# A change to a kernel

A Trainium2 kernel in raw Bass. Each change is traced through the code before it is run; then its result is given, and at the end why.

## The inputs

From the reference program:

~~~python
D_MODEL = 1024
BATCH = 1
SEQ = 256
DEPTH = 2
DEC_BATCH = 1
DEC_SEQ = 64
PAST_LEN = 512
CHUNK = 64
QBLOCK = 128
HEAD_DIM = 64
GROUP_WIDTH = D_MODEL // 4
N_GH = GROUP_WIDTH // HEAD_DIM
RMS_EPS = 1e-6
ROPE_THETA = 10000.0
LRU_WIDTH = GROUP_WIDTH
LRU_BLOCKS = N_GH
LRU_BLOCK = LRU_WIDTH // LRU_BLOCKS
CONV_W = 4
LRU_C = 8.0
MLA_HEADS = N_GH
MLA_Q_RANK = GROUP_WIDTH
MLA_KV_RANK = GROUP_WIDTH // 2
MLA_NOPE = HEAD_DIM
MLA_ROPE = HEAD_DIM // 2
MLA_V = HEAD_DIM
RET_HEADS = N_GH
RET_DK = HEAD_DIM
RET_DV = HEAD_DIM
MLSTM_HEADS = N_GH
MLSTM_DK = HEAD_DIM
MLSTM_DV = HEAD_DIM
FFN_HIDDEN = -(-8 * D_MODEL // (3 * 256)) * 256
IN_SIZES = (LRU_WIDTH, LRU_WIDTH,
            MLA_Q_RANK, MLA_KV_RANK, MLA_ROPE,
            RET_HEADS * RET_DK, RET_HEADS * RET_DK, RET_HEADS * RET_DV, RET_HEADS * RET_DV,
            MLSTM_HEADS * MLSTM_DK, MLSTM_HEADS * MLSTM_DK, MLSTM_HEADS * MLSTM_DV, MLSTM_HEADS * MLSTM_DV,
            2 * MLSTM_HEADS)
~~~

The reference program's inputs, by name, type and shape:

~~~text
x_prompt: float32 [1, 256, 1024]
x_sample: float32 [1, 64, 1024]
cache_mla_ckv: float32 [2, 1, 512, 128]
cache_mla_krope: float32 [2, 1, 512, 32]
state_lru_h: float32 [2, 1, 256]
state_lru_conv: float32 [2, 1, 3, 256]
state_ret: float32 [2, 1, 4, 64, 64]
state_mlstm_C: float32 [2, 1, 4, 64, 64]
state_mlstm_n: float32 [2, 1, 4, 64]
state_mlstm_m: float32 [2, 1, 4]
norm_mix: float32 [2, 1024]
w_in: float32 [2, 1024, 2984]
lru_conv_w: float32 [2, 4, 256]
lru_conv_b: float32 [2, 256]
lru_wa: float32 [2, 4, 64, 64]
lru_ba: float32 [2, 256]
lru_wx: float32 [2, 4, 64, 64]
lru_bx: float32 [2, 256]
lru_lambda: float32 [2, 256]
mla_q_norm: float32 [2, 256]
mla_wq_b: float32 [2, 256, 384]
mla_qn_norm: float32 [2, 64]
mla_qr_norm: float32 [2, 32]
mla_kv_norm: float32 [2, 128]
mla_kr_norm: float32 [2, 32]
mla_wkv_b: float32 [2, 128, 512]
mla_kn_norm: float32 [2, 64]
mlstm_b_if: float32 [2, 8]
out_norm: float32 [2, 1024]
w_out: float32 [2, 1024, 1024]
norm_ffn: float32 [2, 1024]
w_gu: float32 [2, 1024, 5632]
w_down: float32 [2, 2816, 1024]
~~~

## The kernel

This version passes the check below. Parts that the changes do not touch are left out, as marked.

~~~python
from contextlib import ExitStack
import numpy as np
import concourse.bass as bass
from concourse import mybir
ALU = mybir.AluOpType
ACT = mybir.ActivationFunctionType
AX = mybir.AxisListType
F32 = mybir.dt.float32
P = 128
D = 1024
KT = D // P
SEQ, DEC, PAST = 256, 64, 512
DEPTH = 2
T = SEQ + DEC
TP = 384
NT = TP // P
G = 256
H, HD = 4, 64
ROPE = 32
QR = G
KVR = 128
QD = HD + ROPE
# ... lines 23 to 31 left out
PAST_TILES = (3, 5, 6, 4)
# ... lines 33 to 93 left out
NROWS = _n
NGAIN = DEPTH * KT
# ... lines 96 to 159 left out
def build(nc, I, O):
    with ExitStack() as ctx:
        def sb(name, shape):
            return ctx.enter_context(nc.sbuf_tensor(name, shape, F32))
        sems = {}
        def sem(name):
            if name not in sems:
                sems[name] = ctx.enter_context(nc.semaphore(name))
            return sems[name]
# ... lines 169 to 171 left out
        def C(name, rows=P):
            a, n = cat[name]
            return cst[0:rows, a:a + n]
        ident = C("ident")
        xT = sb("xT", [P, KT, T])
        hT = sb("hT", [P, KT, TP])
        mixT = sb("mixT", [P, KT, T])
        rstd = sb("rstd", [P, T])
        cols = sb("cols", [P, NROWS])
        bcn = sb("bcn", [P, DEPTH, KVR + 2 * ROPE])
# ... lines 182 to 189 left out
        pckv = sb("pckv", [P, 4, KVR])
        pkr = sb("pkr", [P, DEPTH, 4, ROPE])
# ... lines 192 to 197 left out
        one_c = sb("one_c", [P, 1])
# ... lines 199 to 203 left out
        yout = hT[:, :, :].rearrange("p k n -> p (k n)").rearrange("p (t n) -> p t n", t=NT)
# ... lines 205 to 218 left out
        qtm = take(NT * H * QD).rearrange("p (t h e) -> p t h e", t=NT, h=H)
        ckvn = take(NT * KVR).rearrange("p (t n) -> p t n", t=NT)
        krn = take(NT * ROPE).rearrange("p (t n) -> p t n", t=NT)
        krr = take(NT * ROPE).rearrange("p (t n) -> p t n", t=NT)
        small = take(192)
        bstart = b
        qlT = view(bstart, 2 * TP).rearrange("p (k n) -> p k n", k=2)
        qls = view(bstart + 2 * TP, 2 * TP).rearrange("p (k n) -> p k n", k=2)
# ... lines 227 to 269 left out
        ytm = part(NT, H, HD)
        ybm = part(NT, H, HD)
        sums = work[:, 0:MSLOTS * 3 * 512].rearrange("p (m s k n) -> p m s k n", m=MSLOTS, s=3, k=4)
# ... lines 273 to 278 stand in the diff
        rows = gate[0:NROWS, 0, 0:P]
        cin = ytm[:, :, :, :].rearrange("p t h e -> p (t h e)")[:, 0:DEPTH * 256].rearrange("p (l k a d) -> p l k a d", l=DEPTH, k=2, a=2)
        yst = sb("yst", [P, 6, NT * H])
# ... lines 282 to 284 left out
        lfr = raw[0:H, 2, :]
# ... lines 286 to 295 left out
        ps = ctx.enter_context(nc.psum_tensor("ps", [P, 8, 512], F32))
        flat = ps[:, :, :].rearrange("p b n -> p (b n)")
        def col(name, i, rows_=P):
            return cols[0:rows_, ROWS[name] + i:ROWS[name] + i + 1]
# ... lines 300 to 307 left out
        before = {}
# ... lines 309 to 315 left out
        def wait_filled(eng, use, l):
            k = banks[use][0]
            eng.wait_ge(filled[k], l * nfill[k] + order[use])
        def claim(pe, use, l):
            for prev in before[use]:
                if prev is not None:
# ... lines 322 to 326 left out
                else:
                    top = max(banks[use])
                    pe.wait_ge(sem("x_turned"), top + 1)
                    if 0 in banks[use]:
                        pe.wait_ge(sem("cols_ready"), 1)
        def bank(use, a, n, rows_=P):
            base = banks[use][0] * 512
            return flat[0:rows_, base + a:base + a + n]
        made = {}
        per = {}
        def need(eng, name, l, n, k=None):
            assert per.setdefault(name, n) == n, name
            eng.wait_ge(sem(name), l * n + (n if k is None else k))
        def stepper(eng, chain):
            def step(ins, name=None, bank_read=None):
                if bank_read is not None:
                    use, l = bank_read
                    k = banks[use][0]
                    ins.then_inc(read[k], 1)
                    eng.wait_ge(read[k], l * nfill[k] + order[use])
                    return
                k = name or chain
                made[k] = made.get(k, 0) + 1
                ins.then_inc(sem(k), 1)
                eng.wait_ge(sem(k), made[k])
# ... lines 352 to 369 left out
        def row(name, n, src):
            SMALL.append((rows[r[name]:r[name] + n, 0:src.shape[-1]], src))
        row("norm_mix", DEPTH * KT, I["norm_mix"].rearrange("l (k p) -> (l k) p", p=P))
# ... lines 373 to 379 left out
        row("q_norm", DEPTH * 2, I["mla_q_norm"].rearrange("l (k p) -> (l k) p", p=P))
# ... lines 381 to 483 left out
        def _(pool):
# ... lines 485 to 516 left out
            for l in range(DEPTH):
                if l == 0:
# ... lines 519 to 522 left out
                    wait_chunk(pool, "ql", 0)
# ... lines 524 to 614 left out
        def _(pe):
            mm = nc.tensor.matmul
# ... lines 617 to 619 left out
            for _ in range(WARM):
                mm(ps[:, 7, 0:P], dmx[:, 0:P], dmx[:, 0:P], start=True, stop=True)
            pe.wait_ge(sem("x_cleared"), 1)
            def turn_x(ks):
                pe.wait_ge(sem(f"x_loaded{ks[0] // (KT // 2)}"), 64 if ks[0] == 0 else 48)
                for k in ks:
                    for t in range(NT):
                        ins = nc.tensor.transpose(ps[:, k, t * P:(t + 1) * P], xtm[:, t, k * P:(k + 1) * P], ident)
# ... lines 628 to 635 stand in the diff
                    need(pe, "squared", 0, 2 * KT, k + 1)
                ins = mm(bank("ms1", 0, T), C("ones"), hT[:, k, 0:T], start=(k == 0), stop=(k == KT - 1))
            fill(ins, "ms1")
            def norm_sum(use, l):
                claim(pe, use, l)
                for n, k in enumerate((0, KT - 2, KT - 1)):
                    if k >= KT - 2:
                        need(pe, "squared", l, 2 * KT, k + 1)
                    else:
# ... lines 645 to 659 stand in the diff
                u = f"{which}t{p}"
                claim(pe, u, l)
                need(pe, "v_raw", l, 4, (0 if which == "mv" else 2) + p + 1)
                if which == "rv":
                    need(pe, "wt_pad", l, 1)
                for t in range(NT):
                    ins = nc.tensor.transpose(bank(u, t * P, P), wt[:, p, t * P:(t + 1) * P], ident)
                fill(ins, u)
            def key_tiles(use, l, ready, n):
                claim(pe, use, l)
                need(pe, ready, l, n)
                for t in range(NT):
                    for p in range(2):
                        ins = nc.tensor.transpose(bank(use, t * G + p * P, P), kf[:, p, t * P:(t + 1) * P], ident)
                fill(ins, use)
            def causal_scores(use, l, h):
                claim(pe, use, l)
                q, k = qh[:, h, :], kf[:, h // 2, :]
                mm(bank(use, 0, 256), k[:, 0:128], q[:, 0:256], start=True, stop=True)
                mm(bank(use, 256, 128), k[:, 128:256], q[:, 128:256], start=True, stop=True)
                fill(mm(bank(use, 448, 64), k[:, 256:384], q[:, 256:320], start=True, stop=True), use)
            def head_out(use, l, h, wready, e, state, cross, mlstm):
# ... lines 682 to 685 left out
                mm(o(0), w[:, 0:128], vaug[:, 0, h, 0:e], start=True, stop=True)
                mm(o(1), w[:, 128:256], vaug[:, 0, h, 0:e], start=True, stop=False)
                mm(o(1), w[:, 256:384], vaug[:, 1, h, 0:e], start=False, stop=True)
                mm(o(2), w[:, 448:576], vaug[:, 2, h, 0:e], start=True, stop=False)
                mm(o(2), cross, state, start=False, stop=True)
                for s, tiles in enumerate(((0, 1), (2,))):
                    for t in tiles:
# ... lines 693 to 695 left out
                        ins = mm(bank(use, 200 + 64 * s, 64, e), a, b_, start=(t == tiles[0]), stop=(t == tiles[-1]))
                fill(ins, use)
            def turn_out(use, l, src, ready):
                claim(pe, use, l)
                need(pe, ready, l, 1)
                for p in range(2):
                    for t in range(NT):
                        ins = nc.tensor.transpose(
                            bank(use, p * 512 + t * P, P),
                            src[:, t, 2 * p:2 * p + 2, :].rearrange("q a e -> q (a e)"), ident)
                fill(ins, use)
            def past_latents(l):
                claim(pe, "cpT", l)
                pe.wait_ge(sem("latents_loaded"), 48 + 80 * l)
                for a in range(4):
# ... lines 711 to 721 stand in the diff
                        lat = pastT[:, (i - 3) * P:(i - 2) * P] if i >= 3 else ckvT[:, i * P:(i + 1) * P]
                        fill(mm(bank(f"kv{i}", 0, 512), lat, wkvb[:, :], start=True, stop=True), f"kv{i}")
# ... lines 724 to 746 stand in the diff
                for t in range(NT):
                    for k in range(KT):
                        ins = mm(bank("kvr", t * 168, 168), hT[:, k, t * P:(t + 1) * P], w[:, k, :],
                                 start=(k == 0), stop=(k == KT - 1))
                fill(ins, "kvr")
                for p in range(2):
                    feature(f"mo{p}", l, "mo", p * P, P)
                if l == 0:
                    pe.wait_ge(sem("cin_loaded"), 16 * len(CIN))
                    wait_bank_read(pe, "ms1", l)
                    for ll in range(DEPTH):
                        for p in range(2):
                            ins = nc.tensor.transpose(ps[:, 3, (2 * ll + p) * P:(2 * ll + p + 1) * P],
                                                      cin[:, ll, p].rearrange("q a d -> q (a d)"), ident)
                    ins.then_inc(sem("rows_turned"), 1)
                for u, a in (("mig", 0), ("mfg", H)):
                    claim(pe, u, l)
                    need(pe, "mif_copied", l, 1)
                    for t in range(NT):
                        ins = nc.tensor.transpose(bank(u, t * P, P, H), mift[:, t, a:a + H], ident)
                    fill(ins, u)
                for p in range(2):
                    feature(f"mv{p}", l, "mv", p * P, P)
                claim(pe, "cnT", l)
                need(pe, "ckv_new", l, 1)
                for t in range(NT):
                    ins = nc.tensor.transpose(bank("cnT", t * P, P), ckvn[:, t, :], ident)
# ... lines 774 to 776 left out
                for t in range(NT):
                    ins = mm(bank("qms", t, 1), qls[:, 0, t * P:(t + 1) * P], C("ones")[:, 0:1], start=True, stop=True)
# ... lines 779 to 781 left out
                for t in range(NT):
                    claim(pe, f"qt{t}", l)
                    for p in range(2):
                        ins = mm(bank(f"qt{t}", 0, H * QD), qlT[:, p, t * P:(t + 1) * P], wqb[:, p, :],
# ... lines 786 to 791 left out
                for p in range(2):
                    feature(f"mq{p}", l, "mq", p * P, P)
                for p in range(2):
                    feature(f"mk{p}", l, "mk", p * P, P)
                need(pe, "ckvT", l, 1)
                latents_out(range(3))
# ... lines 798 to 801 left out
                for n, src in enumerate((r1, nm)):
                    for t in range(NT):
                        ins = nc.tensor.transpose(bank("rT", (n * NT + t) * H, H), src[:, t * P:(t + 1) * P],
                                                  ident[0:H, 0:H])
                fill(ins, "rT")
                claim(pe, "gx", l)
                mm(bank("gx", 0, H), C("ones", H), r3[:, DEC:DEC + H], start=True, stop=True)
                for p in range(2):
                    ins = mm(bank("gx", H + p * DEC, DEC), C("pairrow", H)[:, p * P:(p + 1) * P], r3[:, 0:DEC],
                             start=True, stop=True)
                fill(ins, "gx")
                feature("rq0", l, "rq", 0, P)
# ... lines 814 to 817 left out
                def turn_keys(h, what="kq"):
                    if "k" in what:
# ... lines 820 to 822 left out
                        for i in range(KTILES):
                            ins = nc.tensor.transpose(bank(u, i * P, P, QD), kb[:, i, h, :], ident)
                        fill(ins, u)
                    if "q" in what:
# ... lines 827 to 829 left out
                        for t in range(NT):
                            ins = nc.tensor.transpose(bank(u, t * P, P, QD), qtm[:, t, h, :], ident)
                        fill(ins, u)
                def value_part(p, ks):
                    u = f"rv{p}"
                    if ks[0] == 0:
# ... lines 836 to 838 left out
                    for k in ks:
                        ins = mm(bank(u, 0, T), w[:, k, p * P:(p + 1) * P], hT[:, k, 0:T], start=(k == 0), stop=(k == KT - 1),
                                 skip_group_check=True)
                    if ks[-1] == KT - 1:
                        fill(ins, u)
                d_scores(0)
                for h in range(H):
                    if h + 1 < H:
                        u, name, p = (("rq1", "rq", 1), ("rk0", "rk", 0), ("rk1", "rk", 1))[h]
                        feature(u, l, name, p * P, P)
# ... lines 849 to 1000 left out
                def hidden_units(j):
                    wait_chunk(pe, f"f{j}", l)
                    fa, fb, fc = f"fa{j}", f"fb{j}", f"fc{j}"
                    def raw_h(jj, t):
                        def right(k):
# ... lines 1006 to 1009 left out
                    def h_sum(n, made_n):
                        def right(k):
# ... lines 1012 to 1035 left out
                def turn_y(t, ks, b_, at, ready):
                    w = P if t < 2 else DEC
                    need(pe, "x_new", DEPTH - 1, 2 * KT, KT + ready)
                    for n, k in enumerate(ks):
                        ins = nc.tensor.transpose(ps[0:w, b_, at + n * P:at + (n + 1) * P], xT[:, k, t * P:t * P + w], ident)
                    ins.then_inc(sem("y_turned"), 1)
                for q in range(NQ):
# ... lines 1043 to 1049 left out
                    for r in range(3):
# ... lines 1051 to 1053 left out
                        def raw_a(jj, t, r=r, q=q):
                            def right(k):
# ... lines 1056 to 1058 left out
                            return right
                        def a_sum(n, r=r):
                            return lambda k: aT[:, 2 * (4 * r + k), HT:T] if n is None else a3[:, 4 * r + k, n, :]
# ... lines 1062 to 1087 left out
            def tail_product(r):
                w, n = quarters(f"y{NQ - 1}_{r}", DEPTH - 1)
                for k in range(n):
                    ins = mm(ps[:, 7, 0:HT], w[:, k, 1, 0, :], aT[:, 2 * (4 * r + k) + 1, 0:HT],
# ... lines 1092 to 1105 left out
        def _(act):
# ... lines 1107 to 1112 left out
            act.dma_start(*GAINS, allow_slow_non_contiguous=True).then_inc(sem("gain_rows"), 16)
# ... lines 1114 to 1117 left out
            def rsqrt_(l, dst, src, n, rows_=P, name=None, use=None, tmp=None):
                tmp = dst if tmp is None else tmp
                step(A(tmp, src, ACT.Ln, scale=1.0 / n, bias=eps_c[0:rows_, :]), bank_read=(use, l) if use else None)
                step(A(dst, tmp, ACT.Exp, scale=-0.5), name)
            def sigmoid(x, ones, name):
                step(A(x, x, ACT.Exp, scale=-1.0))
                step(A(x, x, ACT.Ln, bias=ones))
                step(A(x, x, ACT.Exp, scale=-1.0), name)
            def squares(l, which, tiles=range(KT)):
                for k in tiles:
                    if which == 0 and l == 0:
                        act.wait_ge(sem("x_turned"), k + 1)
                    elif which == 0:
                        need(act, "x_new", l - 1, 2 * KT, KT + k + 1)
# ... lines 1132 to 1137 stand in the diff
                wait_filled(act, use, l)
                rsqrt_(l, rstd[:, :], bank(use, 0, T), D, name="rstd", use=use)
            def past_copy(l):
                wait_filled(act, "cpT", l)
                step(A(pastT, bank("cpT", 0, 512), ACT.Copy), "past_T")
                now_read(act, "cpT")
            for l in range(DEPTH):
# ... lines 1145 to 1149 left out
                def key_stats(tiles, n0):
                    for n, i in enumerate(tiles):
                        u = f"kv{i}"
                        wait_filled(act, u, l)
                        kv = bank(u, 0, 512).rearrange("p (h e) -> p h e", h=H)
                        step(A(vb[:, i, :, :], kv[:, :, HD:], ACT.Copy), "vb_ready")
                        if n0 + n > 0:
# ... lines 1157 to 1164 stand in the diff
                latent_squares(0)
                if l > 0:
                    key_stats(PAST_TILES[2:], 2)
                if l == 0:
                    past_copy(0)
# ... lines 1170 to 1184 stand in the diff
                def value_raw(u, p):
                    wait_filled(act, u, l)
                    step(A(wt[:, p, 0:T], bank(u, 0, T), ACT.Copy), "v_raw")
                    now_read(act, u)
                def value_copy(which, grp, p):
                    u = f"{which}t{p}"
                    wait_filled(act, u, l)
                    step(A(vaug[:, :, 2 * p:2 * p + 2, 0:HD],
                           bank(u, 0, NT * P).rearrange("p (t h e) -> p t h e", t=NT, h=2), ACT.Copy), f"vaug_{grp}")
# ... lines 1194 to 1197 left out
                step(A(ckvT[:, 0:3 * P], bank("cnT", 0, 3 * P), ACT.Copy), "ckvT")
                now_read(act, "cnT")
                wait_filled(act, "qms", l)
                rsqrt_(l, small[:, 16:16 + NT], bank("qms", 0, NT), QR, name="qlat_rstd", use="qms")
                for p in range(2):
# ... lines 1203 to 1213 stand in the diff
                    now_read(act, f"mk{p}")
                key_stats(range(3), KTILES - 3)
                need(act, "gate_arg", l, 2)
                sigmoid(gate[:, :, :].rearrange("p t n -> p (t n)"), one_c[:, :], "gate_d")
                need(act, "k_ms", l, KTILES)
                rsqrt_(l, small[:, 100:128], small[:, 72:100], HD, name="k_rstd")
                wait_filled(act, "rT", l)
                step(A(ctm[:, :, :].rearrange("p t h -> p (t h)"), bank("rT", 0, 12), ACT.Copy))
                step(A(em[:, :, :].rearrange("p t h -> p (t h)"), bank("rT", 12, 12), ACT.Exp), bank_read=("rT", l))
                wait_filled(act, "gx", l)
                step(A(glb[:, :], bank("gx", 0, H + 2 * DEC), ACT.Exp), "glb")
                now_read(act, "gx")
                wait_filled(act, "mkt", l)
                step(A(ktm[:, :, :].rearrange("p t n -> p (t n)"), bank("mkt", 0, NT * G), ACT.Copy), "ktm_d")
                now_read(act, "mkt")
                def raw_copy(n):
                    u = ("rq0", "rq1", "rk0", "rk1")[n]
                    wait_filled(act, u, l)
                    step(A(raws[n], bank(u, 0, T), ACT.Copy, scale=1.0 if n < 2 else 0.125), "raw_c")
                    now_read(act, u)
                raw_copy(0)
                for h in range(H):
                    need(act, "dmx", l, H, h + 1)
                    d = dh[:, h % 2, :]
                    step(A(d[:, 0:256], dmx[:, 0:256], ACT.Exp, bias=ctm[:, 0, h:h + 1]))
                    step(A(d[:, 256:384], dmx[:, 256:384], ACT.Exp, bias=ctm[:, 1, h:h + 1]))
                    step(A(d[:, 448:512], dmx[:, 448:512], ACT.Exp, bias=ctm[:, 2, h:h + 1]), "decay_d")
                    if h > 0:
                        raw_copy(h)
                def keys_copy(h):
# ... lines 1244 to 1246 left out
                    step(A(kT[0:QD, :], bank(f"bk{h}", 0, KTILES * P, QD), ACT.Copy), "kT")
                    now_read(act, f"bk{h}")
                def exponentials(h):
# ... lines 1250 to 1252 left out
                    for n, (a, w_) in enumerate(((0, 128), (128, 256), (448, 576))):
                        ins = A(pr[:, a:a + w_], bank(f"bs{h}", a, w_), ACT.Exp,
                                bias=small[:, 128 + 3 * h + n:129 + 3 * h + n],
                                accum_out=small[:, 140 + 3 * h + n:141 + 3 * h + n])
                        step(ins, "probs" if n == 2 else None)
                    now_read(act, f"bs{h}")
                def probs_copy(h):
# ... lines 1260 to 1263 left out
                    step(A(pT[:, 0:384], bank(u, 0, 384), ACT.Copy))
                    step(A(pT[0:64, 384:512], bank(u, 384, 128, 64), ACT.Copy))
                    step(A(pT[:, 512:1024], bank(u, 512, 512), ACT.Copy), "pT")
                    now_read(act, u)
                def conv_input(k):
                    step(A(xpad[:, k, 259:262], cols[:, ROWS["conv0"] + l * 6 + k:ROWS["conv0"] + l * 6 + k + 5:2], ACT.Copy))
                    wait_filled(act, f"lx{k}", l)
                    step(A(xpad[:, k, 3:259], bank(f"lx{k}", 0, SEQ), ACT.Copy))
                    step(A(xpad[:, k, 262:326], bank(f"lx{k}", SEQ, DEC), ACT.Copy), "xpad")
                    now_read(act, f"lx{k}")
                def gelu_input(k):
                    wait_filled(act, f"lg{k}", l)
                    step(A(lg[:, k, 0:SEQ], bank(f"lg{k}", 0, SEQ), ACT.Copy))
                    step(A(lg[:, k, AS:AW], bank(f"lg{k}", SEQ, DEC), ACT.Copy), "lg")
# ... lines 1278 to 1300 left out
                sigmoid(ri[:, :, :, :].rearrange("p g k n -> p (g k n)"), one_c[:, :], "ri")
                wait_filled(act, "rkt", l)
                step(A(ktm[:, :, :].rearrange("p t n -> p (t n)"), bank("rkt", 0, NT * G), ACT.Copy), "ktm_c")
# ... lines 1304 to 1308 left out
                step(A(fl(aw), fl(ay), ACT.Exp), "aw")
                step(A(fl(an), fl(aw), ACT.Ln), "an")
                need(act, "rg_arg", l, 2)
                sigmoid(raw[:, 0:2, :].rearrange("p k n -> p (k n)"), one_c[:, :], "rg_sig")
# ... lines 1313 to 1346 left out
                for q in range(NQ):
                    if l == DEPTH - 1 and q == NQ - 1:
                        for t in range(2):
                            act.wait_ge(sem("y_turned"), t + 1)
                            step(A(yout[:, t, 0:512], ps[:, 6 + t, :], ACT.Copy), "y_out")
                        act.wait_ge(sem("y_turned"), 3)
                        step(A(yout[0:DEC, 2, 0:512], ps[0:DEC, 0, :], ACT.Copy), "y_out_s")
                        act.wait_ge(sem("y_turned"), 5)
                        step(A(yout[:, 0:2, 512:768], ps[:, 1, :].rearrange("p (t n) -> p t n", t=2), ACT.Copy), "y_out")
                        act.wait_ge(sem("y_turned"), 6)
                        step(A(yout[0:DEC, 2, 512:768], ps[0:DEC, 2, 0:256], ACT.Copy), "y_out_s")
# ... lines 1358 to 1360 left out
                    step(A(p1c[:, q % 2, :], bank(f"ya{q}", 0, HT), ACT.Copy), "p1_copied")
# ... lines 1362 to 1364 left out
            step(A(yout[0:DEC, 2, 768:1024], ps[0:DEC, 0, 0:256], ACT.Copy), "y_out_s")
            act.wait_ge(sem("y_turned"), 9)
            step(A(yout[:, 0:2, 896:1024], ps[:, 1, 0:256].rearrange("p (t n) -> p t n", t=2), ACT.Copy), "y_out")
            act.dma_start(O["ys"][0, :, 768:1024], yout[0:DEC, 2, 768:1024]).then_inc(sem("y_written"), 16)
        @block.vector
        def _(dve):
# ... lines 1371 to 1374 left out
            step(v.memset(one_c[:, :], 1.0), "set_up")
            step(v.memset(xtm[DEC:P, 2, :], 0.0), "x_cleared")
            step(v.memset(hT[:, :, T:TP], 0.0), "x_cleared")
# ... lines 1378 to 1382 left out
            for k in range(KT):
                dve.wait_ge(sem("pre_filled"), k + 1)
                step(v.tensor_copy(xT[:, k, :], ps[:, k, 0:T]), "x_turned")
            def normalise(l, gain):
                need(dve, "rstd", l, 2, 1)
                for k in range(KT):
                    step(v.scalar_tensor_tensor(out=hT[:, k, 0:T], in0=xT[:, k, :], scalar=col(gain, l * KT + k),
                                                in1=rstd[:, :], op0=ALU.mult, op1=ALU.mult), "normed")
# ... lines 1391 to 1400 left out
            def group_tail(l, grp, y, stat):
# ... lines 1402 to 1404 left out
                step(v.tensor_reduce(yst[:, stat, :], ysq[:, :, :, :].rearrange("p t h e -> p (t h) e"), AX.X, ALU.add),
# ... lines 1406 to 1411 left out
            def group_out(l, use, k0, gated_):
                wait_filled(dve, use, l)
                for p in range(2):
                    gain = col("out_norm", l * KT + k0 + p)
                    if gated_:
                        ins = v.scalar_tensor_tensor(out=mixT[:, k0 + p, :], in0=bank(use, p * 512, T), scalar=gain,
                                                     in1=gate[:, p, :], op0=ALU.mult, op1=ALU.mult)
                    else:
                        ins = v.tensor_scalar(mixT[:, k0 + p, :], bank(use, p * 512, T), gain, None, ALU.mult)
# ... lines 1421 to 1446 left out
            def state_tables():
                dve.wait_ge(sem("rows_turned"), 3)
                step(v.tensor_copy(ct[:, :, :, 0:HD], ps[:, 3, :].rearrange("p (l h d) -> p l h d", l=DEPTH, h=H)), "ct_ready")
            for l in range(DEPTH):
                if l == 0:
# ... lines 1452 to 1457 stand in the diff
                    for n, i in enumerate(tiles):
                        need(dve, "k_squared", l, KTILES, n0 + n + 1)
                        step(v.tensor_copy(kb[:, i, :, 0:HD],
                                           bank(f"kv{i}", 0, 512).rearrange("p (h e) -> p h e", h=H)[:, :, 0:HD]),
# ... lines 1462 to 1474 stand in the diff
                else:
                    dve.wait_ge(sem("rows_turned"), 2)
                    step(v.tensor_copy(cols[:, NGAIN:], ps[:, 7, NGAIN:NROWS]), "cols_ready")
                query_latents(0)
                if l > 0:
                    key_copies(PAST_TILES[2:], 2)
# ... lines 1481 to 1486 stand in the diff
                step(v.tensor_copy(ckvn[:, :, :], kvr[:, :, 0:KVR]))
                step(v.tensor_copy(krn[:, :, :], kvr[:, :, KVR:160]), bank_read=("kvr", l))
                sc = ysq[:, :, :, :].rearrange("p t h e -> p t (h e)")
# ... lines 1490 to 1497 stand in the diff
                                     small[:, 0:3].unsqueeze(2).broadcast_to([P, NT, KVR]), ALU.mult))
                step(v.tensor_tensor(ckvn[:, :, :], ckvn[:, :, :],
                                     bcn[:, l, 0:KVR].unsqueeze(1).broadcast_to([P, NT, KVR]), ALU.mult), "ckv_new")
# ... lines 1501 to 1503 left out
                    now_read(dve, f"mo{p}")
                wait_filled(dve, "mig", l)
                step(v.tensor_scalar(gif[:, :], bank("mig", 0, T, H), col("b_i", l, H), None, ALU.add), bank_read=("mig", l))
# ... lines 1507 to 1513 stand in the diff
                                     bcn[:, l, KVR:KVR + ROPE].unsqueeze(1).broadcast_to([P, NT, ROPE]), ALU.mult))
                c2, sn, lo, hi = rope_t(None, None, False)
                rt = sc[:, :, 0:32]
                step(v.tensor_tensor(lo(rt), hi(krn[:, :, :]), sn, ALU.mult))
                step(v.tensor_tensor(hi(rt), lo(krn[:, :, :]), sn, ALU.mult))
                step(v.tensor_tensor(krr[:, :, :], krn[:, :, :], c2, ALU.mult))
                step(v.tensor_tensor(lo(krr[:, :, :]), lo(krr[:, :, :]), lo(rt), ALU.subtract))
                step(v.tensor_tensor(hi(krr[:, :, :]), hi(krr[:, :, :]), hi(rt), ALU.add), "krope_new")
# ... lines 1522 to 1528 stand in the diff
                for t in range(NT):
                    wait_filled(dve, f"qt{t}", l)
                    step(v.tensor_scalar(qtm[:, t, :, :].rearrange("p h e -> p (h e)"), bank(f"qt{t}", 0, H * QD),
                                         small[:, 16 + t:17 + t], None, ALU.mult), bank_read=(f"qt{t}", l))
                now_made(dve, "q_copied")
                one = C("ones", H)[:, 0:1]
                for a, e, init in ((0, SEQ, 0.0), (SEQ, T, m0[:, l:l + 1])):
                    step(v.tensor_tensor_scan(bro[:, a:e], C("ones", H)[:, 0:1].broadcast_to([H, e - a]), lfr[:, a:e],
                                              0.0, ALU.mult, ALU.add))
                    step(v.tensor_tensor_scan(mro[:, a:e], lfr[:, a:e], gif[:, a:e], init, ALU.add, ALU.max))
                step(v.tensor_tensor(r1[:, 0:T], gif[:, :], bro[:, :], ALU.subtract))
                step(v.tensor_tensor(r2[:, :], bro[:, :], mro[:, :], ALU.subtract))
# ... lines 1541 to 1547 stand in the diff
                step(v.tensor_reduce(small[:, 56:68], s12[:, :, HD:], AX.X, ALU.add), "q_ms")
                for p in range(2):
                    wait_filled(dve, f"mq{p}", l)
                    for a in range(2):
                        rs = slice(a * HD, (a + 1) * HD)
# ... lines 1553 to 1559 stand in the diff
                                     small[:, 32:44].unsqueeze(2).broadcast_to([P, 12, ROPE]), ALU.mult))
                step(v.tensor_tensor(q12[:, :, HD:], q12[:, :, HD:],
                                     bcn[:, l, KVR + ROPE:].unsqueeze(1).broadcast_to([P, 12, ROPE]), ALU.mult))
                c2, sn, lo, hi = rope_t(None, None, True)
                x, tmp = qtm[:, :, :, HD:], qsq[:, :, :, 0:32]
# ... lines 1565 to 1614 left out
                def key_rows():
                    for i in range(KTILES):
                        src = krr[:, i, :] if i < 3 else pkr[:, l, i - 3, :]
                        step(v.tensor_copy(kb[:, i, :, HD:], src.unsqueeze(1).broadcast_to([P, H, ROPE])))
                    need(dve, "k_rstd", l, 1)
                    k28 = kb[:, :, :, :].rearrange("p k h e -> p (k h) e")
                    step(v.tensor_tensor(k28[:, :, 0:HD], k28[:, :, 0:HD],
                                         small[:, 100:128].unsqueeze(2).broadcast_to([P, 28, HD]), ALU.mult), "kb_ready")
# ... lines 1623 to 1650 left out
                def maxima(h):
                    wait_filled(dve, f"bs{h}", l)
                    for n, (a, w_) in enumerate(((0, 128), (128, 256), (448, 576))):
                        step(v.tensor_reduce(small[:, 128 + 3 * h + n:129 + 3 * h + n], bank(f"bs{h}", a, w_), AX.X, ALU.max,
                                             negate=True), "probs_max" if n == 2 else None)
                def b_out(h):
                    need(dve, "probs", l, H, h + 1)
                    rs3 = small[:, 152 + 3 * h:155 + 3 * h]
                    step(v.reciprocal(rs3, small[:, 140 + 3 * h:143 + 3 * h]))
# ... lines 1660 to 1898 left out
    arrays, ins, outs = {}, {}, {}
# ... lines 1900 to 1902 left out
        ins[name] = nc.dram_tensor(f"in_{name}", a.shape, _mybir.dt.from_np(a.dtype), kind="ExternalInput").ap()
# ... lines 1904 to 1911 left out
~~~

## The check

Each version is built for the chip and then run in the instruction-level simulator with its race detector on. The run must end, and the outputs must be finite and agree with the reference within bounds. A version can fail by a data race, a semaphore race, a deadlock, NaN or inf, wrong values, a read of memory that it has not written, or a refusal by the build. The simulator fills memory that was never written with NaN and refuses most reads of bytes that still belong to an earlier tile.

## Change 1, to the kernel above

~~~diff
--- before.py
+++ after.py
@@ -273,6 +273,7 @@
         a3 = work[:, MSLOTS * 3 * 512:MSLOTS * 3 * 512 + (FT // 2) * 3 * HT].rearrange("p (k s n) -> p k s n", s=3, n=HT)
         xg = work[:, MSLOTS * 3 * 512:MSLOTS * 3 * 512 + KT * T].rearrange("p (k n) -> p k n", k=KT)
         h3 = mixT[:, :, :].rearrange("p k n -> p (k n)")[:, 0:3 * 4 * HT].rearrange("p (s k n) -> p s k n", s=3, k=4)
+        xgm = mixT
         dhf = dh[:, :, :].rearrange("p a n -> p (a n)")
         ysq = dhf[:, 0:NT * G].rearrange("p (t h e) -> p t h e", t=NT, h=H)
         pastT = ybm[:, :, :, :].rearrange("p t h e -> p (t h e)")[:, 256:768]
@@ -628,8 +629,13 @@
                     ins.then_inc(sem("pre_filled"), 1)
             turn_x(range(0, KT // 2))
             turn_x(range(KT // 2, KT))
+            pe.wait_ge(sem("x_turned"), 1)
             claim(pe, "ms1", 0)
             for n, k in enumerate((0, 2, 4, 5, 6, 7)):
+                if n == 4:
+                    pe.wait_ge(sem("gain_rows"), 16)
+                    nc.tensor.transpose(ps[:, 0, 0:NGAIN], rows[0:NGAIN, :], ident[0:NGAIN, 0:NGAIN]).then_inc(
+                        sem("rows_turned"), 1)
                 if n < 2:
                     pe.wait_ge(sem("sq_pairs"), n + 1)
                 else:
@@ -645,15 +651,15 @@
                         pe.wait_ge(sem("sq_six"), l)
                     ins = mm(bank(use, 0, T), C("ones"), hT[:, k, 0:T], start=(n == 0), stop=(k == KT - 1))
                 fill(ins, use)
-            def feature(use, l, name, c, m, wait_h=False, ks=range(KT)):
+            def feature(use, l, name, c, m, right=hT, ks=range(KT)):
                 if ks[0] == 0:
                     claim(pe, use, l)
                     wait_chunk(pe, name, l)
                 w = chunk(name, l, 256)
                 for k in ks:
-                    if wait_h:
-                        need(pe, "normed", l, KT, k + 1)
-                    ins = mm(bank(use, 0, T, m), w[:, k, c:c + m], hT[:, k, 0:T], start=(k == 0), stop=(k == KT - 1))
+                    if right is not hT:
+                        need(pe, "mix_gained", l, KT, k + 1)
+                    ins = mm(bank(use, 0, T, m), w[:, k, c:c + m], right[:, k, 0:T], start=(k == 0), stop=(k == KT - 1))
                 if ks[-1] == KT - 1:
                     fill(ins, use)
             def value_tiles(which, l, p):
@@ -711,11 +717,6 @@
                     ins = nc.tensor.transpose(bank("cpT", a * P, P), pckv[:, a, :], ident)
                 fill(ins, "cpT")
             for l in range(DEPTH):
-                if l == 0:
-                    pe.wait_ge(sem("gain_rows"), 16)
-                    pe.wait_ge(sem("x_turned"), 1)
-                    nc.tensor.transpose(ps[:, 0, 0:NGAIN], rows[0:NGAIN, :], ident[0:NGAIN, 0:NGAIN]).then_inc(
-                        sem("rows_turned"), 1)
                 def latents_out(tiles):
                     for i in tiles:
                         claim(pe, f"kv{i}", l)
@@ -724,23 +725,27 @@
                 if l > 0:
                     need(pe, "past_T", l, 1)
                     latents_out(PAST_TILES[0:2])
+                    feature("ql0", l, "ql", 0, P, xgm, range(0, 4))
                     norm_sum("ms1", l)
+                    feature("ql0", l, "ql", 0, P, xgm, range(4, KT))
                     latents_out(PAST_TILES[2:])
-                if l > 0:
                     pe.wait_ge(sem("recleared"), 6 * l)
-                feature("ql0", l, "ql", 0, P, wait_h=True)
-                feature("ql1", l, "ql", P, P, ks=range(0, 6))
+                else:
+                    feature("ql0", l, "ql", 0, P, xgm)
+                feature("ql1", l, "ql", P, P, xgm, range(0, 6))
                 if l == 0:
                     past_latents(0)
-                feature("ql1", l, "ql", P, P, ks=range(6, KT))
+                feature("ql1", l, "ql", P, P, xgm, range(6, KT))
                 if l == 0:
                     pe.wait_ge(sem("rows_loaded"), 16 * len(ROWLOADS))
                     pe.wait_ge(sem("x_turned"), KT)
                     nc.tensor.transpose(ps[:, 7, 0:NROWS], rows[:, :], ident[0:NROWS, 0:NROWS]).then_inc(
                         sem("rows_turned"), 1)
+                    need(pe, "past_T", l, 1)
+                    latents_out(PAST_TILES[0:2])
                     pe.wait_ge(sem("cols_ready"), 2)
-                    need(pe, "past_T", l, 1)
-                    latents_out(PAST_TILES)
+                    latents_out(PAST_TILES[2:])
+                need(pe, "normed", l, KT)
                 claim(pe, "kvr", l)
                 wait_chunk(pe, "kvr", l)
                 w = chunk("kvr", l, 168)
@@ -1132,6 +1137,8 @@
                     else:
                         need(act, "x_new", l, 2 * KT, k + 1)
                     step(A(hT[:, k, 0:T], xT[:, k, :], ACT.Square), "squared")
+                    if which == 0 and l > 0:
+                        step(A(xgm[:, k, :], xT[:, k, :], ACT.Copy, scale=col("norm_mix", l * KT + k)), "mix_gained")
                     if which == 1:
                         step(A(xg[:, k, :], xT[:, k, :], ACT.Copy, scale=col("norm_ffn", l * KT + k)), "x_gained")
             def norm_stat(use, l):
@@ -1157,8 +1164,8 @@
                             need(act, "k_ms", l, KTILES, n0 + n)
                         step(A(ksq[:, :, :], kv[:, :, 0:HD], ACT.Square), "k_squared")
                 def latent_squares(p):
-                    wait_filled(act, f"ql{p}", l)
-                    step(A(qls[:, p, 0:T], bank(f"ql{p}", 0, T), ACT.Square), "qlat_sq")
+                    need(act, "qlat_raw", l, 2, p + 1)
+                    step(A(qls[:, p, 0:T], qls[:, p, 0:T], ACT.Square), "qlat_sq")
                 need(act, "arena_b", l, 1)
                 if l > 0:
                     key_stats(PAST_TILES[0:2], 0)
@@ -1170,15 +1177,15 @@
                 latent_squares(1)
                 if l == 0:
                     key_stats(PAST_TILES, 0)
-                need(act, "kvr_ms", l, 1)
+                need(act, "kvr_gif_args", l, 2, 1)
                 step(A(small[:, 0:NT], small[:, 8:8 + NT], ACT.Ln, scale=1.0 / KVR, bias=eps_c[:, :]))
                 step(A(small[:, 3:3 + NT], small[:, 11:11 + NT], ACT.Ln, scale=1.0 / ROPE, bias=eps_c[:, :]))
-                step(A(small[:, 0:6], small[:, 0:6], ACT.Exp, scale=-0.5), "kvr_rstd")
+                step(A(small[:, 0:6], small[:, 0:6], ACT.Exp, scale=-0.5), "kvr_gif_done")
                 if l == 0:
                     act.wait_ge(sem("cols_ready"), 2)
-                need(act, "gif_abs", l, 1)
+                need(act, "kvr_gif_args", l, 2, 2)
                 step(A(lfr[:, :], lfr[:, :], ACT.Exp, scale=-1.0))
-                step(A(lfr[:, :], lfr[:, :], ACT.Ln, bias=one_c[0:H, :]), "gif_ln")
+                step(A(lfr[:, :], lfr[:, :], ACT.Ln, bias=one_c[0:H, :]), "kvr_gif_done")
                 if l == 0:
                     act.wait_ge(sem("lam"), 1)
                     A(lamt[:, 1, :], lamt[:, 0, :], ACT.Exp, scale=-1.0).then_inc(sem("lam_exp"), 1)
@@ -1203,11 +1210,11 @@
                     value_copy("mv", "d", p)
                 need(act, "q_copied", l, 1)
                 step(A(qsq[:, :, :, :].rearrange("p t h e -> p (t h e)"),
-                       qtm[:, :, :, :].rearrange("p t h e -> p (t h e)"), ACT.Square), "q_squared")
+                       qtm[:, :, :, :].rearrange("p t h e -> p (t h e)"), ACT.Square), "q_stats")
                 need(act, "q_ms", l, 1)
                 step(A(small[:, 20:32], small[:, 44:56], ACT.Ln, scale=1.0 / HD, bias=eps_c[:, :]))
                 step(A(small[:, 32:44], small[:, 56:68], ACT.Ln, scale=1.0 / ROPE, bias=eps_c[:, :]))
-                step(A(small[:, 20:44], small[:, 20:44], ACT.Exp, scale=-0.5), "q_rstd")
+                step(A(small[:, 20:44], small[:, 20:44], ACT.Exp, scale=-0.5), "q_stats")
                 for p in range(2):
                     wait_filled(act, f"mk{p}", l)
                     step(A(kf[:, p, 0:T], bank(f"mk{p}", 0, T), ACT.Copy, scale=0.125), "mk_ready")
@@ -1452,6 +1459,8 @@
                     dve.wait_ge(sem("pre_filled"), KT)
                     dve.wait_ge(sem("rows_turned"), 1)
                     step(v.tensor_copy(cols[:, 0:NGAIN], ps[:, 0, 0:NGAIN]), "cols_ready")
+                    for k in range(KT):
+                        step(v.tensor_scalar(xgm[:, k, :], xT[:, k, :], col("norm_mix", k), None, ALU.mult), "mix_gained")
                 now_made(dve, "arena_b")
                 normalise(l, "norm_mix")
                 def key_copies(tiles, n0):
@@ -1462,13 +1471,15 @@
                              bank_read=(f"kv{i}", l))
                         step(v.tensor_reduce(small[:, 72 + 4 * i:76 + 4 * i], ksq[:, :, :], AX.X, ALU.add), "k_ms")
                 def query_latents(p):
-                    need(dve, "qlat_sq", l, 2, p + 1)
-                    step(v.tensor_scalar(qlT[:, p, 0:T], bank(f"ql{p}", 0, T), col("q_norm", 2 * l + p), None, ALU.mult))
+                    wait_filled(dve, f"ql{p}", l)
+                    step(v.tensor_tensor(qls[:, p, 0:T], bank(f"ql{p}", 0, T), rstd[:, :], ALU.mult), "qlat_raw")
+                    step(v.scalar_tensor_tensor(out=qlT[:, p, 0:T], in0=bank(f"ql{p}", 0, T), scalar=col("q_norm", 2 * l + p),
+                                                in1=rstd[:, :], op0=ALU.mult, op1=ALU.mult))
                     now_read(dve, f"ql{p}")
-                    if p == 0:
-                        return
+                def latent_sum():
                     step(v.memset(qlT[:, :, T:TP], 0.0), "qlat")
                     step(v.memset(qls[:, 0, T:TP], 0.0))
+                    need(dve, "qlat_sq", l, 2)
                     step(v.tensor_tensor(qls[:, 0, 0:T], qls[:, 0, 0:T], qls[:, 1, 0:T], ALU.add), "qlat")
                 if l > 0:
                     key_copies(PAST_TILES[0:2], 0)
@@ -1481,6 +1492,7 @@
                 query_latents(1)
                 if l == 0:
                     key_copies(PAST_TILES, 0)
+                latent_sum()
                 wait_filled(dve, "kvr", l)
                 kvr = bank("kvr", 0, 504).rearrange("p (t n) -> p t n", t=NT)
                 step(v.tensor_copy(mift[:, :, :], kvr[:, :, 160:168]), "mif_copied")
@@ -1490,8 +1502,8 @@
                 step(v.tensor_tensor(sc[:, :, 0:KVR], ckvn[:, :, :], ckvn[:, :, :], ALU.mult))
                 step(v.tensor_tensor(sc[:, :, KVR:KVR + ROPE], krn[:, :, :], krn[:, :, :], ALU.mult))
                 step(v.tensor_reduce(small[:, 8:11], sc[:, :, 0:KVR], AX.X, ALU.add))
-                step(v.tensor_reduce(small[:, 11:14], sc[:, :, KVR:KVR + ROPE], AX.X, ALU.add), "kvr_ms")
-                need(dve, "kvr_rstd", l, 1)
+                step(v.tensor_reduce(small[:, 11:14], sc[:, :, KVR:KVR + ROPE], AX.X, ALU.add), "kvr_gif_args")
+                need(dve, "kvr_gif_done", l, 2, 1)
                 if l == 0:
                     dve.wait_ge(sem("consts_loaded"), 16 * 5)
                 step(v.tensor_tensor(ckvn[:, :, :], ckvn[:, :, :],
@@ -1507,7 +1519,7 @@
                 wait_filled(dve, "mfg", l)
                 step(v.tensor_scalar(gff[:, :], bank("mfg", 0, T, H), col("b_f", l, H), None, ALU.add), bank_read=("mfg", l))
                 step(v.scalar_tensor_tensor(out=lfr[:, :], in0=gff[:, :], scalar=-1.0, in1=gff[:, :],
-                                            op0=ALU.mult, op1=ALU.max), "gif_abs")
+                                            op0=ALU.mult, op1=ALU.max), "kvr_gif_args")
                 step(v.tensor_tensor(krn[:, :, :], krn[:, :, :],
                                      small[:, 3:6].unsqueeze(2).broadcast_to([P, NT, ROPE]), ALU.mult))
                 step(v.tensor_tensor(krn[:, :, :], krn[:, :, :],
@@ -1522,7 +1534,7 @@
                 if l == 0:
                     state_tables()
                     lam_tables()
-                need(dve, "gif_ln", l, 1)
+                need(dve, "kvr_gif_done", l, 2, 2)
                 step(v.scalar_tensor_tensor(out=lfr[:, :], in0=gff[:, :], scalar=0.0, in1=lfr[:, :],
                                             op0=ALU.min, op1=ALU.subtract))
                 need(dve, "qlat_rstd", l, 1)
@@ -1541,7 +1553,7 @@
                 step(v.tensor_scalar(r3[:, 0:DEC], r2[:, SEQ:T], m0[:, l:l + 1], None, ALU.add))
                 step(v.tensor_scalar(r3[:, DEC:DEC + H], ident[0:H, 0:H], r3[:, DEC - 1:DEC], None, ALU.mult))
                 step(v.tensor_scalar(nm[:, 0:T], mro[:, :], -1.0, None, ALU.mult), "m_rows")
-                need(dve, "q_squared", l, 1)
+                need(dve, "q_stats", l, 2, 1)
                 q12 = qtm[:, :, :, :].rearrange("p t h e -> p (t h) e")
                 s12 = qsq[:, :, :, :].rearrange("p t h e -> p (t h) e")
                 step(v.tensor_reduce(small[:, 44:56], s12[:, :, 0:HD], AX.X, ALU.add))
@@ -1553,7 +1565,7 @@
                         ins = v.tensor_copy(qh[rs, 2 * p + a, :], ps[rs, banks[f"mq{p}"][0], 0:T])
                         step(ins, "mq_ready" if a else None)
                     now_read(dve, f"mq{p}")
-                need(dve, "q_rstd", l, 1)
+                need(dve, "q_stats", l, 2, 2)
                 step(v.tensor_tensor(q12[:, :, 0:HD], q12[:, :, 0:HD],
                                      small[:, 20:32].unsqueeze(2).broadcast_to([P, 12, HD]), ALU.mult))
                 step(v.tensor_tensor(q12[:, :, HD:], q12[:, :, HD:],
~~~

### Trace

1. The hunks, in order.
 - `xgm = mixT`: a second name for the [128, 8, 320] SBUF tensor.
 - PE, before `ms1`: the gain-row transpose into `ps[:, 0, 0:NGAIN]` moves to trip n == 4 of the sum, with `x_turned >= 1` ahead of it.
 - `feature`: `wait_h` becomes `right`, with a wait on `mix_gained`.
 - PE layer head: the old transpose goes; `ql0`, `ql1` read `xgm`; layer 1 splits `ql0` around `norm_sum`; layer 0 splits `latents_out` around `cols_ready >= 2`; `need(pe, "normed", l, KT)` precedes `kvr`.
 - ACT `squares`: a scaled copy into `xgm` for l > 0, under `mix_gained`.
 - ACT `latent_squares`: in place on `qls`, after `qlat_raw`.
 - ACT and DVE: `kvr_ms`/`gif_abs` become `kvr_gif_args`; `kvr_rstd`/`gif_ln` become `kvr_gif_done`; `q_squared`/`q_rstd` become `q_stats`.
 - DVE at l == 0: eight `tensor_scalar` writes to `xgm`, under `mix_gained`.
 - DVE `query_latents` and new `latent_sum`: `rstd` is applied after the product.

2. Gain transpose. Is bank 0 free when it is written? NGAIN = 2*8 = 16 columns of bank 0. `x_turned >= 1` means that DVE has copied tile 0 out of bank 0, and the increment rides on that copy. The source `rows` is guarded by `gain_rows >= 16`, the full count of one DMA. Does `ms1` share the bank? PE waits `wait_bank_read(pe, "ms1", l)` before it writes `ps[:, 3, ...]`, which points to bank 3. `cols[:, 0:16]` is copied after `rows_turned >= 1`. Closed.

3. The arithmetic of the deferred rstd. Before: sum over k of w * (x * gain * rstd). Now: (sum of w * x * gain) * rstd, with `rstd` varying along the token column, which is the free dimension of `bank("ql0", 0, T)`. `qls` gets raw * rstd and `qlT` gets raw * q_norm * rstd, so the values agree. DVE holds one PSUM tensor input in each of the two instructions, the other tensor being SBUF, so the PSUM rule of one tensor input is kept. `rstd` is already waited for on DVE by `need(dve, "rstd", l, 2, 1)` in `normalise`, earlier in the same stream.

4. `qls` handoff. DVE writes `qls[:, p]` and increments `qlat_raw`; ACT waits for 2l + p + 1, squares in place, increments `qlat_sq`; `latent_sum` waits for 2l + 2 before the add. For l = 0: 1, 2, then 2. For l = 1: 3, 4, then 4. The memset of `qls[:, 0, T:TP]` touches columns 320 to 383, which the squares on 0 to 319 do not. No gap there.

5. The merged names. `kvr_gif_args`: both increments come from DVE, the first after the reduce and the second after the `lfr` write, counts 1, 2 for l = 0 and 3, 4 for l = 1. `kvr_gif_done`: both from ACT, in the order waited for. `q_stats`: both from ACT, with `need(..., l, 2, 1)` and `need(..., l, 2, 2)`. One engine increments each, and each step waits for its own increment before the next, so count 1 always means the first event. All three hold.

6. `mixT` as `xgm` in layer 1. Old readers of its bytes include `h3`, also a view of `mixT`. ACT's copy sits behind `need(act, "x_new", l - 1, 2 * KT, KT + k + 1)`, the post-FFN residual. The FFN lines that read `h3` are left out, so the printed code decides nothing against it.

7. `mix_gained` has increments from two engines: DVE for l = 0 and ACT for l = 1. PE waits for `need(pe, "mix_gained", l, KT, k + 1)`, that is 1 to 8 and then 9 to 16. Those totals suit 8 from DVE followed by 8 from ACT. What does `step` itself wait for? Its lines are `made[k] = made.get(k, 0) + 1`, `ins.then_inc(sem(k), 1)`, `eng.wait_ge(sem(k), made[k])`. The dict `made = {}` stands beside `per = {}` in `build`, outside `stepper`; it is one count per name for all engines, advanced in the order in which the program text is traced.

8. The tracing order. The printed engine bodies stand in the order pool, pe, act, vector; the ACT body with its whole `for l in range(DEPTH)` precedes `@block.vector`. While ACT is traced, the condition `which == 0 and l > 0` holds only at l = 1, so eight steps take `made["mix_gained"]` from 0 to 8, and ACT's own waits carry 1 to 8. The vector body is traced next. At l == 0, `for k in range(KT): step(v.tensor_scalar(xgm[:, k, :], ...), "mix_gained")` continues the same count: k = 0 waits for 9, k = 3 for 12, k = 7 for 16.

9. Run DVE at layer 0. `pre_filled >= 8` and `rows_turned >= 1` are met, `cols_ready` reaches 1, and the k = 0 product raises `mix_gained` from 0 to 1. DVE's next instruction is `wait_ge(mix_gained, 9)`. The k = 1 product is behind that wait, so DVE adds nothing more. Can ACT supply eight? Its increments are for layer 1, each behind `x_new` of layer 0. DVE has not begun `normalise(0, "norm_mix")` nor the remainder of layer 0, including the query latents on which ACT's layer 0 waits through `qlat_raw`.

10. PE confirms the closure. Its layer-0 `ql0` passes k = 0 with `mix_gained >= 1` and stands at k = 1 for 2. `ql0` is never filled. ACT goes on to `need(act, "arena_b", l, 1)`; that event comes from `now_made(dve, "arena_b")`, which is after DVE's stuck loop. All three engines stand, and no other printed line increments `mix_gained`.

11. Could another name shared across engines show that the count is meant to span them? The printed steps with names in the diff are each incremented by one engine: `x_turned`, `cols_ready`, `normed` by DVE, `squared`, `past_T` by ACT. `mix_gained` is the printed case that crosses. If the vector body were traced ahead of ACT's, the counts would be 1 to 8 and 9 to 16 and would run, so the finding depends on tracing in text order, the order of the printed bodies.

12. The split `ql0` in layer 1, in brief: k 0 to 3 claim and begin, `norm_sum` runs in its own bank, k 4 to 7 finish. Claims between those uses depend on the bank table, which is left out.

13. Weighing: the own-step wait for 9 at DVE's first gained tile is met on every schedule, early in layer 0 and before any layer-1 access. ACT's weakened own waits of 1 to 8 for layer 1 would come only later. The forecast is a hang, with DVE held at `mix_gained >= 9`, PE at 2 and ACT at `arena_b`.

Verdict before the run: it deadlocks (chance of passing: 8 in 100).

### Result

The version deadlocked.

~~~text
DeadlockException: Deadlock detected!
simulate(): machine quiescent with 40 timeline(s) still parked — deadlock:
  core 0 I-1488: parked on SemWait { wait: SyncWait { sync_type: semaphore, id: 164, ant_name: Some("mix_gained"), wait_mode: sem_ge_imm, wait_value: Some(2), wait_reg: None }, receive_overhead_ns: 29 }
  core 0 I-426: parked on SemWait { wait: SyncWait { sync_type: semaphore, id: 137, ant_name: Some("ckv_new"), wait_mode: sem_ge_imm, wait_value: Some(1), wait_reg: None }, receive_overhead_ns: 8 }
  core 0 I-5759: parked on SemWait { wait: SyncWait { sync_type: semaphore, id: 208, ant_name: Some("arena_b"), wait_mode: sem_ge_imm, wait_value: Some(1), wait_reg: None }, receive_overhead_ns: 4 }
  core 0 I-7061: parked on SemWait { wait: SyncWait { sync_type: semaphore, id: 164, ant_name: Some("mix_gained"), wait_mode: sem_ge_imm, wait_value: Some(9), wait_reg: None }, receive_overhead_ns: 7 }
[cut]
~~~

## Trying a fix

Step 9 found it, on the shared count of steps 7 and 8: I-7061 at `mix_gained` 9 is DVE's own wait, I-1488 at 2 is PE, and I-5759 at `arena_b` 1 is ACT. The repair needs one name per incrementing engine. The message is cut.

~~~diff
--- before.py
+++ after.py
@@ -659,5 +659,5 @@
                 for k in ks:
                     if right is not hT:
-                        need(pe, "mix_gained", l, KT, k + 1)
+                        pe.wait_ge(sem(f"mix_gained{l}"), k + 1)
                     ins = mm(bank(use, 0, T, m), w[:, k, c:c + m], right[:, k, 0:T], start=(k == 0), stop=(k == KT - 1))
                 if ks[-1] == KT - 1:
@@ -1139,5 +1139,5 @@
                     step(A(hT[:, k, 0:T], xT[:, k, :], ACT.Square), "squared")
                     if which == 0 and l > 0:
-                        step(A(xgm[:, k, :], xT[:, k, :], ACT.Copy, scale=col("norm_mix", l * KT + k)), "mix_gained")
+                        step(A(xgm[:, k, :], xT[:, k, :], ACT.Copy, scale=col("norm_mix", l * KT + k)), f"mix_gained{l}")
                     if which == 1:
                         step(A(xg[:, k, :], xT[:, k, :], ACT.Copy, scale=col("norm_ffn", l * KT + k)), "x_gained")
@@ -1461,5 +1461,5 @@
                     step(v.tensor_copy(cols[:, 0:NGAIN], ps[:, 0, 0:NGAIN]), "cols_ready")
                     for k in range(KT):
-                        step(v.tensor_scalar(xgm[:, k, :], xT[:, k, :], col("norm_mix", k), None, ALU.mult), "mix_gained")
+                        step(v.tensor_scalar(xgm[:, k, :], xT[:, k, :], col("norm_mix", k), None, ALU.mult), "mix_gained0")
                 now_made(dve, "arena_b")
                 normalise(l, "norm_mix")
~~~

DVE waits for 1 to 8 on `mix_gained0`, ACT for 1 to 8 on `mix_gained1`, and PE for `k + 1` on its layer's name. One semaphore is added; the change itself turned six names into three and added two, so the total returns to the old one. The remaining risk is a race that the hang hid, in the reuse of `mixT` or `qls`, or in a bank claim resting on left-out lines. Chance of passing: 77 in 100.

The patched version passed the check.

The run confirms that separate names end the hang and that the races the forecast feared do not occur in the simulator; the patched version was not run on a chip. The patch cures the fault and adds one semaphore name. "The repair needs one name per incrementing engine" is too strong: `mix_gained` could stay one name if both producers left `step` and waited for written-out values, 1 to 8 and 9 to 16, and PE's `need` became a plain `pe.wait_ge` for `l * KT + k + 1`.

## Why change 1 failed

The deciding rule comes from the code: `step` takes its number from `made` in build order, across all engines, while the semaphore counts in run order. Before the change, each printed name given to `step` was incremented by one engine, whose build order is also its run order, so the two counts could not part.

A chip would hang too (not run): the wait is unsatisfiable, which the Trainium skill, in "Debugging Trainium Hangs", lists as a usual cause of a kernel hang.

The trace in hindsight. The forecast was right and so was its cause. Steps 8 and 9 decided it, and step 10 also foretold where PE and ACT would stand; both waits are in the message, though it names no engine. The result settles the condition in step 11, that the bodies are traced in text order. Step 6 (earlier readers of `mixT`) and step 12 (the bank table behind the split `ql0`) rested on left-out lines; the patched version leaves both as they were and passed, which clears them in the simulator only. The weakened ACT waits that step 13 names are gone from the patched version: ACT still waits for 1 to 8, but on `mix_gained1`, which DVE does not increment.

To carry over. When a change lets a second engine increment a semaphore through a helper that numbers waits with one shared build-time count, write out the value each wait gets in build order and compare it with the order in which the increments happen at run time.
